# Hybrid transformer stack with recurrent, latent and sparse attention layers on 256 tokens

A Trainium2 kernel in Tile, and a series of changes to it. Each change is traced through the code, then its result is given.

`Builder` collects steps, each with a weight load and matmul code. `flush` writes them out, loading `AHEAD` steps early and running a step's second half one step late. Most weight products take three matmuls over a high and a low float32r part (`mm3`), accumulate mostly in `acc` banks, and are evacuated by the scalar and vector engines into tagged SBUF tiles. In `layer2` the attention pieces are jobs: `at` gives each a due time on `clock`, which counts matmul columns, and every `mm3` calls `poll`, which writes the due jobs between the unit matmuls. `when`, `free` and `z_of` hold a job in `held` until the marks in `S` that it needs exist. Data dependences and tag slots order the engines, and the tiles of one tag are first written in code order.

## The inputs

The reference program's inputs, by name, type and shape:

~~~text
x: float32 [1, 256, 1024]
p: float32 [2, 1, 256, 256]
positions: int32 [1, 256]
norm_gains: float32 [2, 4, 1024]
ffn_w_in: float32 [2, 2, 1024, 5632]
ffn_w_out: float32 [2, 2, 2816, 1024]
ple_w_gate: float32 [2, 1024, 1024]
ple_w_in: float32 [2, 256, 1024]
a_w_in: float32 [1, 1024, 4096]
a_lb_logits: float32 [2, 1024]
a_out_gain: float32 [1, 128]
a_w_out: float32 [1, 1024, 1024]
kv_norm_in: float32 [1024]
kv_w_down: float32 [1024, 320]
kv_latent_norm: float32 [256]
kv_w_up: float32 [256, 4096]
b_w_dq: float32 [1, 1024, 512]
b_q_norm: float32 [1, 512]
b_w_uq: float32 [1, 512, 3072]
b_w_out: float32 [1, 2048, 1024]
final_norm: float32 [1024]
c_2: float32 [1, 1024]
w_ada_2: float32 [2, 1024, 3072]
b_ada_2: float32 [2, 3072]
g_pre_2: float32 [2, 1024]
g_post_2: float32 [2, 1024]
w_in_2: float32 [2, 1024, 3864]
w_out_2: float32 [2, 1024, 1024]
pe_k_2: float32 [2, 32, 64]
pe_v_2: float32 [2, 32, 64]
w_ck1_2: float32 [2, 2048, 64]
w_ck2_2: float32 [2, 64, 64]
w_cv1_2: float32 [2, 2048, 64]
w_cv2_2: float32 [2, 64, 64]
~~~

## The kernel

This version passes the check below. Parts that the changes do not touch are left out, as marked.

~~~python
import math
from contextlib import ExitStack, contextmanager
import numpy as np
import concourse.bass as bass
import concourse.tile as tile
from concourse import bass_isa
from concourse import mybir
from concourse._compat import with_exitstack
F32 = mybir.dt.float32
F32R = mybir.dt.float32r
BF = mybir.dt.bfloat16
I32 = mybir.dt.int32
AF = mybir.ActivationFunctionType
OP = mybir.AluOpType
AX = mybir.AxisListType
D = 1024
FF = 2816
EPS = 1e-6
BIG = 2.0 ** 100
NEGM = -1e30
LAG = 1
AHEAD = 2
HPT = 60
READY, SOFT, TURNED, WINS, NSA, MOBA = 9600, 16000, 4000, 20000, 22000, 11000
AHEAD_OF = 150
INV_FREQ = [
    1065353216, 1061157137, 1058010522, 1054337179, 1050798235, 1047712803, 1043732615, 1040747895,
# ... lines 28 to 30 left out
C_DIST, C_DISTC, C_OKC, C_INVF, C_SGN, C_ID, C_MASK, C_COLS = (
# ... lines 32 to 55 left out
class Step:
    __slots__ = ("load", "tok", "joint", "first", "grp")
    def __init__(self, load, tok, joint, first, grp):
        self.load, self.tok, self.joint, self.first, self.grp = load, tok, joint, first, grp
class Builder:
    def __init__(self, ctx, tc, a, stop=None):
        self.tc, self.nc, self.a, self.stop = tc, tc.nc, a, stop
        pool = lambda n, b, **k: ctx.enter_context(tc.tile_pool(name=n, bufs=b, **k))
# ... lines 64 to 83 left out
    def t4(self, dt=F32, name="t4"):
        return self.t4p.tile([128, 1024], dt, name=name, tag="t4")
    def t4v(self, k, dt=F32, name="t4"):
        return self.t4(dt, name).rearrange("p (k n) -> p k n", k=k)
    def t4hl(self, name):
        return [self.t4v(4, F32R, name) for _ in range(2)]
    def t2(self, dt=F32, name="t2"):
        return self.t2p.tile([128, 512], dt, name=name, tag="t2")
    def t1(self, dt=F32, name="t1"):
        return self.t1p.tile([128, 256], dt, name=name, tag="t1")
    def prob(self):
        return self.pp.tile([128, 416], F32, name="P", tag="P")
    def small(self, n, name="sm"):
        return self.smallp.tile([128, 16], F32, name=name, tag="sm")[:, :n]
    def acc(self):
        return self.accp.tile([128, 512], F32, name="acc", tag="acc")
    def att(self):
        return self.attp.tile([128, 512], F32, name="att", tag="att")
    def tr(self):
        return self.attp.tile([128, 512], F32, name="tr", tag="att")
    def unit(self, parts, nk, n, order=None, spare=False, pool=False):
        nc = self.nc
        raw = self.rawp.tile([128, 2048], F32, name="raw", tag="raw")[:, :nk * n].rearrange("p (k n) -> p k n", k=nk)
        for view, ap in parts:
            nc.sync.dma_start(out=view(raw), in_=ap)
        if self.then:
            self.then()
            self.then = None
        per = max(1, 1024 // n)
        out = []
        for k in range(0, nk, per):
            m = min(per, nk - k)
            hl = [p.tile([128, 1024], F32R, name=g, tag=g)[:, :m * n].rearrange("p (k n) -> p k n", k=m)
                  for p, g in (((self.t4p, "t4"),) * 2 if spare else ((self.whip, "whi"), (self.wlop, "wlo")))]
            for src, dst in order or [(lambda r: r,) * 2]:
                x = src(raw[:, k:k + m])
                nc.scalar.copy(out=dst(hl[0]), in_=x)
                (nc.gpsimd if pool else nc.vector).tensor_tensor(out=dst(hl[1]), in0=x, in1=dst(hl[0]), op=OP.subtract)
            out += [[x[:, i] for x in hl] for i in range(m)]
        return out
    def kunit(self, w, k0, nk, c0, n, **how):
        ap = w[k0 * 128:(k0 + nk) * 128, c0:c0 + n].rearrange("(k p) n -> p k n", p=128)
        return self.unit([(lambda r: r, ap)], nk, n, **how)
    @staticmethod
    def cols(w, s):
        return [x[:, s] for x in w]
    def mm3(self, out, l, r, first, last):
        self.poll()
        self.clock += 3 * (r[0].free_size() + 32)
        for i, (x, y) in enumerate(((0, 0), (0, 1), (1, 0))):
            self.nc.tensor.matmul(out, lhsT=l[x], rhs=r[y], start=first and i == 0, stop=last and i == 2)
    def mm(self, out, l, r, start=True, stop=True):
        self.clock += 4 * r.free_size() * max(l.shape[0], 64) * max(l.free_size(), 64) // 128 ** 2
        self.nc.tensor.matmul(out, lhsT=l, rhs=r, start=start, stop=stop)
    def add(self, load=None, tok=None, joint=None, first=None):
        self.steps.append(Step(load, tok, joint, first, self.grp))
    @contextmanager
    def group(self, on=True):
        self.ngrp += 1
        keep, self.grp = self.grp, self.ngrp if on else self.grp
        yield
        self.grp = keep
    def later(self, fn, age=1):
        self.dq.append([age, fn])
    def at(self, cols, fn):
        self.njobs += 1
        self.jobs.append((self.clock + cols, self.njobs, fn))
    def paced(self, cols, space, fn):
        t = max(cols, self.pace - self.clock)
        self.at(t, fn)
        self.pace = self.clock + t + space
    def when(self, cond, fn):
        if cond():
            fn()
        else:
            self.held.append((cond, fn))
    def run_job(self):
        job = min(self.jobs, key=lambda j: j[:2])
        self.jobs.remove(job)
        keep, self.inside = self.inside, True
        job[2]()
        self.inside = keep
    def wake(self):
        due = [h for h in self.held if h[0]()]
        self.held = [h for h in self.held if h not in due]
        for _, fn in due:
            self.at(0, fn)
    def poll(self):
        if self.inside:
            return
        self.wake()
        while self.jobs and min(j[0] for j in self.jobs) <= self.clock:
            self.run_job()
            self.wake()
    def until(self, done):
        while not done():
            self.run_job()
            self.wake()
    def event(self):
        due = [d for d in self.dq if d[0] <= 0]
        self.dq = [[d[0] - 1, d[1]] for d in self.dq if d[0] > 0]
        for _, fn in due:
            fn()
    def weave(self, main, extra):
        keep, self.steps = self.steps, []
# ... lines 189 to 194 left out
        for i, m in enumerate(ms):
            self.steps.append(m)
            while k < len(es) and (k + 1) * n <= (i + 1) * len(es) + n // 2:
                self.steps.append(es[k])
                k += 1
    def flush(self):
        st, W, wait = self.steps, {}, []
        n = len(st)
        def load(j):
            if j < n:
                W[j] = st[j].load() if st[j].load else None
        begun = set()
        def begin(j, t):
            if st[j].first and (j, t) not in begun:
                begun.add((j, t))
                st[j].first(t)
# ... lines 211 to 222 left out
        for i in range(n):
# ... lines 224 to 228 left out
            load(i + AHEAD)
            wait.append(i)
            last = g is not None and (i + 1 == n or st[i + 1].grp != g)
            while wait and (last or len(wait) > LAG) and (last or g is None or st[wait[0]].grp != g):
                if last and len(wait) == 1 and i + 1 < n:
                    begin(i + 1, 0)
                second()
        while wait:
            second()
        while self.dq:
# ... lines 239 to 241 left out
    def setup(self):
        nc, a, const = self.nc, self.a, self.const
        self.idt = const.tile([128, 128], F32, name="idt")
        nc.scalar.dma_start(out=self.idt, in_=a["consts"][:, C_ID:C_ID + 128])
        self.X = [const.tile([128, D], F32, name=f"X{t}") for t in range(2)]
        self.half = const.tile([128, 16], F32, name="half")
# ... lines 248 to 250 left out
        self.hT = [const.tile([128, 8, 256], F32R, name=f"hT{s}") for s in range(2)]
# ... lines 252 to 257 left out
    def setup_rest(self):
        nc, a = self.nc, self.a
        self.C = self.const.tile([128, C_ID], F32, name="C")
# ... lines 261 to 266 left out
    def columns(self, name, rows):
# ... lines 268 to 276 left out
        self.gc[name] = self.const.tile([128, o], F32, name=name)
        nc.vector.tensor_copy(out=self.gc[name], in_=ps)
    def gcol(self, n, i=0, k=1):
        name, o = self.go[n]
        return self.gc[name][:, o + i:o + i + k]
    def stat(self, t, g, ss):
        junk = self.junkp.tile([128, 512], BF, name="junk", tag="junk")
        self.nc.scalar.activation(out=junk, in_=self.X[t][:, g * 512:(g + 1) * 512], func=AF.Square, scale=D ** -0.5,
                                  accum_out=ss[:, g:g + 1])
    def after(self, t, g, nxt):
# ... lines 287 to 319 left out
        if nxt == "final":
            self.later(lambda: nc.gpsimd.tensor_scalar(out=X, in0=X, scalar1=r, scalar2=1.0, op0=OP.mult, op1=OP.mult))
    def rsqrt(self, ss, w=1):
        nc = self.nc
        ms, r = self.small(w, "ms"), self.small(w, "rstd")
        if isinstance(ss, tuple):
            nc.vector.tensor_scalar(out=ms, in0=ss[0], scalar1=ss[1], scalar2=EPS, op0=OP.add, op1=OP.add)
        else:
            nc.vector.tensor_scalar(out=ms, in0=ss, scalar1=EPS, scalar2=None, op0=OP.add)
        nc.gpsimd.tensor_tensor(out=r, in0=ms, in1=self.half[:, :w], op=OP.pow)
        return r
    def rstd(self, src, n):
        junk, ss = self.junkp.tile([128, 512], BF, name="junk", tag="junk"), self.small(1, "ss")
        self.nc.scalar.activation(out=junk[:, :n], in_=src, func=AF.Square, scale=n ** -0.5, accum_out=ss)
        return self.rsqrt(ss)
    def put_T(self, t, src, nk, outs, shift=None):
        nc = self.nc
        for g in range(0, nk, 4):
# ... lines 338 to 341 left out
            for gains, dst in outs:
                h = self.h32p.tile([128, 512], F32, name="h32", tag="h32").rearrange("p (k n) -> p k n", k=4)[:, :m]
# ... lines 344 to 351 left out
    def hT_dst(self, g):
        return [x[:, g:g + 4] for x in self.hT]
    def split(self, src, dst):
        self.nc.scalar.copy(out=dst[0], in_=src)
        self.nc.vector.tensor_tensor(out=dst[1], in0=src, in1=dst[0], op=OP.subtract)
# ... lines 357 to 360 left out
    def tsl(self, v, k, t):
        return [x[:, k, t * 128:(t + 1) * 128] for x in v]
    def ffn(self, l, j, nxt, r=None):
# ... lines 364 to 366 left out
        S = {} if r is None else r
        def aT(k, t):
            return self.tsl(S["aT", k // 4], k % 4, t)
        def first(t):
            S["r", t] = self.norm(t, gains)
# ... lines 372 to 378 left out
        for c in range(6):
            n = 512 if c < 5 else 256
            nk = 1024 // n
            for k0 in range(0, 8, nk):
                def load(c=c, k0=k0, n=n, nk=nk):
                    parts = []
                    for g in range(2):
# ... lines 386 to 408 left out
    def residual(self, f, nxt="plain"):
        def fin(t, ps):
            X = self.X[t]
# ... lines 412 to 420 left out
    def out_proj(self, nk, load, aT, fin, last=2):
        S = {}
        for kp in range(nk // 2):
            def tok(t, w, kp=kp):
                if kp == 0:
                    S[t] = [self.acc() for _ in range(2)]
                end = kp == nk // 2 - 1
                for g, k in ((0, 0), (0, 1), (1, 0), (1, 1)) if end else ((0, 0), (1, 0), (0, 1), (1, 1)):
                    self.mm3(S[t][g], aT(kp * 2 + k, t), self.cols(w[k], slice(g * 512, (g + 1) * 512)),
                                 kp == 0 and k == 0, end and k == 1)
                if end:
                    with self.tc.high_priority(offset=60):
                        fin(t, S[t])
            if kp == nk // 2 - last:
                self.ngrp += 1
            keep, self.grp = self.grp, self.ngrp if kp >= nk // 2 - last else self.grp
            self.add(lambda kp=kp: load(kp), tok)
            self.grp = keep
    def act_gemm(self, w, c0, n, fin, first=None, K=8, h=None, **how):
        S = {}
        h = h or (lambda k, t: self.tsl(self.hT, k, t))
        per = min(K, 2048 // n)
        k0 = 0
        while k0 < K:
            nk = min(per, K - k0)
            def tok(t, wt, k0=k0, nk=nk):
                if k0 == 0:
                    S[t] = self.acc()
                for k in range(nk):
                    self.mm3(S[t][:, :n], h(k0 + k, t), wt[k],
                             k0 + k == 0, k0 + k == K - 1)
                if k0 + nk == K:
                    with self.tc.high_priority(offset=60):
                        fin(t, S[t])
            self.add(lambda k0=k0, nk=nk: self.kunit(w, k0, nk, c0, n, **how), tok,
                     first=first if k0 == 0 else None)
            k0 += nk
    def ple(self, l, nxt):
        nc, a = self.nc, self.a
        S = {}
# ... lines 461 to 475 left out
        def tok_in(t, w):
            S["in", t] = self.t4(name="pin")
            ps = [self.acc() for _ in range(2)]
            for g in range(2):
# ... lines 480 to 482 left out
                nc.scalar.copy(out=S["in", t][:, s], in_=ps[g])
        def fin(g):
            def f(t, ps):
                s = slice(g * 512, (g + 1) * 512)
# ... lines 487 to 492 left out
        def first(t):
            S["r", t] = self.norm(t, gains)
# ... lines 495 to 498 left out
    def lower_bounds(self):
        nc = self.nc
        lb = self.lb = self.const.tile([128, 24], F32, name="lb")
# ... lines 502 to 512 left out
    def hgrn(self):
        nc, a = self.nc, self.a
        w = a["a_w_in"][0]
        S = {"v": {}, "sg": {}, "fqk": {}, "og": {}}
# ... lines 517 to 527 left out
        def fin_g(hg):
# ... lines 529 to 532 left out
            return f
        def feat(hg, h2, kind):
            def joint(wt):
                if kind == "f" and h2 == 0:
                    S["fqk"][hg] = [self.t4v(4, name=n) for n in ("F", "q", "k")]
                fqk = S["fqk"][hg]
                ps = self.acc()
                for i in range(2):
                    for k in range(8):
                        self.mm3(ps[:, i * 256:(i + 1) * 256], self.cols(wt[k], slice(i * 128, (i + 1) * 128)),
                                 [x[:, k] for x in self.hT], k == 0, k == 7)
                psv = ps.rearrange("p (h n) -> p h n", h=2)
                hs = slice(2 * h2, 2 * h2 + 2)
                if kind == "q":
                    nc.scalar.activation(out=fqk[1][:, hs], in_=psv, func=AF.Copy, scale=128.0 ** -0.5)
                    return
                nc.scalar.activation(out=fqk[0][:, hs], in_=psv, func=AF.Sigmoid)
                nc.scalar.activation(out=fqk[2][:, hs], in_=psv, func=AF.Sigmoid, scale=-1.0)
                lb = self.lb
                for i in range(2):
                    h = hg * 4 + 2 * h2 + i
                    nc.vector.tensor_scalar(out=fqk[0][:, 2 * h2 + i], in0=fqk[0][:, 2 * h2 + i],
                                            scalar1=lb[:, 8 + h:9 + h], scalar2=lb[:, h:h + 1],
                                            op0=OP.mult, op1=OP.add)
                    nc.vector.tensor_scalar(out=fqk[2][:, 2 * h2 + i], in0=fqk[2][:, 2 * h2 + i],
                                            scalar1=lb[:, 8 + h:9 + h], scalar2=None, op0=OP.mult)
            return joint
        def chain(hg):
            fqk = S["fqk"][hg]
            F, A, B = (x.rearrange("p h n -> p (h n)") for x in fqk)
# ... lines 563 to 584 left out
            T = F
            coarse = {}
            for lev, m in enumerate((1, 2, 4, 8, 16, 32, 64)):
# ... lines 588 to 612 left out
                if m < 64:
                    T2 = self.t2(name="T")[:, :nb]
                    nc.vector.tensor_tensor(out=T2, in0=Tv[:, :, 0], in1=Tv[:, :, 1], op=OP.mult)
                    T = T2
# ... lines 617 to 664 left out
    def rope_tables(self):
# ... lines 666 to 675 left out
        for name, turn in (("cosT", 0.25), ("sinT", 0.0)):
            n, r = self.t2(name="turns")[:, :256], const.tile([128, 256], F32, name=name)
# ... lines 678 to 690 left out
        self.cosT, self.sinT = tabs
    def rope(self, ps, scale, dst):
        nc = self.nc
        q, w = self.t1(name="rope0"), self.t1(name="rope1")
# ... lines 695 to 700 left out
    def shared_kv(self):
        nc, a, const = self.nc, self.a, self.const
        S = {}
        kvT = {}
        self.ckvT = [const.tile([128, 2, 256], F32R, name=f"ckvT{s}") for s in range(2)]
        self.krT = const.tile([128, 256], F32, name="krT")
# ... lines 707 to 710 left out
        def first(t):
            S["r", t] = self.norm(t, self.gcol("norm_gains", 32, 8), more=[(self.gcol("kv_norm_in", 0, 8), dst)])
        def fin(t, ps):
            c = self.t2(name="ckv")
            nc.scalar.activation(out=c[:, :320], in_=ps[:, :320], func=AF.Copy, scale=S["r", t])
# ... lines 716 to 720 left out
        def put(t, c):
            self.put_T(t, c, 2, [(self.gcol("kv_latent_norm", 0, 2), lambda g: self.ckvT)])
            if t == 1:
                pt = self.tr()[:, :256]
                for u in range(2):
                    nc.tensor.transpose(pt[:, u * 128:(u + 1) * 128], S["c", u][:, 256:384], self.idt)
                self.rope(pt, 1.0, self.krT)
        with self.group():
            self.act_gemm(a["kv_w_down"], 0, 320, fin, first=first, h=lambda k, t: self.tsl(kvT[k // 4 * 4], k % 4, t))
        return S
    def exps(self, ps, bias, P, rs, more=0):
        nc = self.nc
        mx = self.small(2, "mx")
        for t, s in enumerate((slice(0, 128), slice(128, 384))):
            o = s.start + (t + 1) * more
            nc.vector.tensor_tensor_reduce(out=P[:, s], in0=ps[:, o:o + s.stop - s.start], in1=bias[:, s], scale=-1.0,
                                           scalar=3e38, op0=OP.add, op1=OP.min, accum_out=mx[:, t:t + 1])
            nc.scalar.activation(out=P[:, s], in_=P[:, s], func=AF.Exp, scale=-1.0, bias=mx[:, t:t + 1],
                                 accum_out=rs[:, t:t + 1])
    def scaled(self, P, r):
        for t, s in enumerate((slice(0, 128), slice(128, 384))):
            self.nc.gpsimd.tensor_scalar(out=P[:, s], in0=P[:, s], scalar1=r[:, t:t + 1], scalar2=1.0, op0=OP.mult,
                                         op1=OP.mult)
    def softmax(self, ps, bias):
        P, rs, ri = self.prob()[:, :384], self.small(2, "rs"), self.small(2, "ri")
        self.exps(ps, bias, P, rs)
        self.nc.vector.reciprocal(out=ri, in_=rs)
        self.scaled(P, ri)
        return P
    def pT_of(self, P):
        nc = self.nc
        self.clock += 3 * 256
        pt = self.tr()[:, :384]
        for k in range(3):
            nc.tensor.transpose(pt[:, k * 128:(k + 1) * 128], P[:, k * 128:(k + 1) * 128], self.idt)
        PT = self.ptp.tile([128, 384], F32, name="PT", tag="PT")
        nc.vector.tensor_copy(out=PT, in_=pt)
        return PT
    def mla(self):
        nc, a = self.nc, self.a
        S = {}
        gains = self.gcol("norm_gains", 32 + 8, 8)
        cqT = [x[:, 0:4] for x in self.hT]
        def make_mask(_):
            cmask = S["mask"] = self.t4(name="cmask")[:, :384]
            nc.vector.tensor_scalar(out=cmask, in0=self.C[:, C_DIST:C_DIST + 384], scalar1=1e6, scalar2=NEGM,
                                    op0=OP.is_gt, op1=OP.mult)
        def first(t):
            S["r", t] = self.norm(t, gains)
        def fin_dq(t, ps):
            c = self.t2(name="cq")
            nc.scalar.activation(out=c, in_=ps, func=AF.Copy, scale=S["r", t])
            r = self.rstd(c, 512)
            nc.vector.tensor_scalar(out=c, in0=c, scalar1=r, scalar2=None, op0=OP.mult)
            self.later(lambda: self.put_T(t, c, 4, [(self.gcol("b_q_norm", 0, 4), lambda g: cqT)]))
        scale = 192.0 ** -0.5
        def kv_up(g):
            def tok(t, w):
                if t == 0:
                    S["V", g] = self.t4(name="V").rearrange("p (t n) -> p t n", t=2)
                ps = self.acc()
                for k in range(2):
                    self.mm3(ps.rearrange("p (h n) -> p h n", h=4), self.tsl(self.ckvT, k, t),
                             [x.rearrange("p (h c n) -> p h c n", h=4, c=2)[:, :, 1] for x in w[k]], k == 0, k == 1)
                nc.vector.tensor_copy(out=S["V", g][:, t], in_=ps)
            def joint(w):
                KT = S["K", g] = self.t4(name="KT").rearrange("p (h n) -> p h n", h=4)
                for h2 in range(2):
                    ps = self.acc()
                    for i in range(2):
                        for k in range(2):
                            c = (2 * h2 + i) * 256
                            self.mm3(ps[:, i * 256:(i + 1) * 256], self.cols(w[k], slice(c, c + 128)),
                                     [x[:, k] for x in self.ckvT], k == 0, k == 1)
                    nc.vector.tensor_copy(out=KT[:, 2 * h2:2 * h2 + 2], in_=ps.rearrange("p (h n) -> p h n", h=2))
            return tok, joint
        def load_q(c0):
            src = lambda r: r.rearrange("p k (h n) -> p k h n", h=2)
            order = [(lambda r: src(r)[:, :, :, 0:128], lambda r: src(r[:, :, 0:256])),
# ... lines 800 to 803 left out
            def joint(w):
                qT = self.t2(name="qT").rearrange("p (h n) -> p h n", h=2)
                ps = self.acc()
                for i in range(2):
                    for k in range(4):
                        self.mm3(ps[:, i * 256:(i + 1) * 256], self.cols(w[k], slice(i * 128, i * 128 + 128)),
                                 [x[:, k] for x in cqT], k == 0, k == 3)
                nc.scalar.activation(out=qT, in_=ps.rearrange("p (h n) -> p h n", h=2), func=AF.Copy, scale=scale)
                pr = self.acc()[:, :256]
                for k in range(4):
                    self.mm3(pr, self.cols(w[k], slice(256, 384)), [x[:, k] for x in cqT], k == 0, k == 3)
                qr = self.t1(name="qr")
                self.rope(pr, scale, qr)
                self.at(READY, lambda: attend(g, h2, qT, qr))
            return joint
        def attend(g, h2, qT, qr):
            KT, V = S["K", g], S["V", g]
# ... lines 821 to 828 left out
            with self.tc.high_priority(offset=AHEAD_OF):
                P = [self.softmax(p, S["mask"]) for p in ps]
            PT = []
            def turn():
                PT.extend(self.pT_of(p) for p in P)
                self.at(TURNED, out)
            def out():
                po = self.att().rearrange("p (h n) -> p h n", h=2)
                for i in range(2):
                    vs = slice((2 * h2 + i) * 128, (2 * h2 + i + 1) * 128)
                    self.mm(po[:, i], V[:, 0, vs], PT[i][:, 0:256], True, False)
                    self.mm(po[:, i, 128:], V[:, 1, vs], PT[i][:, 256:384], False, True)
                if h2 == 0:
                    S["o", g] = self.t4hl("oT")
                self.split(po, [x[:, 2 * h2:2 * h2 + 2] for x in S["o", g]])
                S["done", g * 2 + h2] = True
            self.at(SOFT, turn)
        def up(g):
            tok, joint = kv_up(g)
            self.add(lambda: self.kunit(a["kv_w_up"], 0, 2, g * 1024, 1024), tok, joint)
# ... lines 849 to 862 left out
    def ada_start(self):
        self.cs = self.const.tile([128, 8], F32, name="cs")
        self.nc.scalar.activation(out=self.cs, in_=self.gcol("c_2", 0, 8), func=AF.Silu)
        self.mod = {}
    def ada(self, l):
        nc, a = self.nc, self.a
        S = {}
        w = a["w_ada_2"][l]
        def load(c, kp):
# ... lines 872 to 877 left out
            raw = self.rawp.tile([128, 2048], F32, name="raw", tag="raw")
# ... lines 879 to 881 left out
        def joint(c, kp):
            def f(raw):
                s = S["acc"][c]
                for k in range(2):
                    nc.vector.scalar_tensor_tensor(out=s, in0=raw[:, k * 1024:(k + 1) * 1024],
                                                   scalar=self.cs[:, kp * 2 + k:kp * 2 + k + 1], in1=s,
                                                   op0=OP.mult, op1=OP.add)
            return f
        def total(c):
            tot = self.t4(name="tot")
            nc.gpsimd.partition_all_reduce(tot, S["acc"][c], 128, bass_isa.ReduceOp.add)
            if c == 2:
                GP = self.t4(name="GP")
# ... lines 895 to 898 left out
            col = S["col", c] = self.modp.tile([128, 8], F32, name=f"col{c}", tag=f"col{c}")
# ... lines 900 to 910 left out
    def bias(self, slope):
        b = self.biasp.tile([128, 416], F32, name="bias", tag="bias")[:, :414]
        self.nc.gpsimd.tensor_scalar(out=b, in0=self.C[:, C_DIST:C_DIST + 414], scalar1=-(2.0 ** -(slope + 1)),
                                     scalar2=1.0, op0=OP.mult, op1=OP.mult)
        return b
# ... lines 916 to 919 left out
    def layer2(self, l):
        nc, a = self.nc, self.a
        w, w_out = a["w_in_2"][l], a["w_out_2"][l]
        S = {}
# ... lines 924 to 927 left out
        def fin_vm(t, ps):
            if t == 0:
                S["vm"] = self.t4(name="vm").rearrange("p (t n) -> p t n", t=2)
            nc.vector.tensor_copy(out=S["vm"][:, t], in_=ps)
        self.ngrp += 1
        self.grp = self.ngrp
        self.act_gemm(w, 1024, 512, fin_vm, first=first)
        self.grp = None
        self.add(lambda: load_cmp(), None, lambda wt: cmp(wt))
        for k0, nk in ((0, 3), (3, 3), (6, 2)):
            def tok(t, wt, k0=k0, nk=nk):
                if k0 == 0:
                    S["vv", t] = self.acc()
                for k in range(nk):
                    self.mm3(S["vv", t][:, :304].rearrange("p (b n) -> p b n", b=2), self.tsl(self.hT, k0 + k, t),
                             [bass.AP(tensor=x.tensor, offset=x[:, 128:].offset, ap=[list(x.ap[0]), [256, 2], [1, 152]])
                              for x in wt[k]], k0 + k == 0, k0 + k == 7)
                if k0 == 6:
                    vv = S["v", t] = self.t2(name="vsw")
                    nc.vector.tensor_copy(out=vv[:, :304], in_=S["vv", t][:, :304])
                    gt = S["gt", t] = self.miscp.tile([128, 24], F32, name="gates", tag=f"gates{t}")
                    nc.scalar.activation(out=gt, in_=S["vv", t][:, 280:304], func=AF.Exp, scale=-1.0)
                    nc.vector.tensor_scalar(out=gt, in0=gt, scalar1=1.0, scalar2=None, op0=OP.add)
                    nc.vector.reciprocal(out=gt, in_=gt)
            def joint(wt, k0=k0, nk=nk):
                if k0 == 0:
                    S["kk"] = [self.att() for _ in range(2)]
                for k in range(nk):
                    for i in range(2):
                        self.mm3(S["kk"][i][:, :256], self.cols(wt[k], slice(i * 256, i * 256 + 128)),
                                 [x[:, k0 + k] for x in self.hT], k0 + k == 0, k0 + k == 7)
                if k0 == 6:
                    for i in range(2):
                        nc.scalar.copy(out=S["keys"][i][:, -256:], in_=S["kk"][i][:, :256])
            self.add(lambda k0=k0, nk=nk: self.kunit(w, k0, nk, 2816, 536), tok, joint)
        def two(wt):
            ps = self.acc()
            for i in range(2):
                for k in range(8):
                    self.mm3(ps[:, i * 256:(i + 1) * 256], self.cols(wt[k], slice(i * 128, (i + 1) * 128)),
                             [x[:, k] for x in self.hT], k == 0, k == 7)
            return ps.rearrange("p (h n) -> p h n", h=2)
        def pair_unit(c0):
            parts, order = [], []
            for g in range(2):
                parts.append((lambda r, g=g: r[:, :, g * 128:(g + 1) * 128],
                              w[:, c0 + g * 256:c0 + g * 256 + 128].rearrange("(k p) n -> p k n", p=128)))
                order.append((lambda r, g=g: r[:, :, g * 128:(g + 1) * 128].rearrange("p k (i n) -> p k i n", i=2),
                              lambda r, g=g: r.rearrange("p k (i g n) -> p k i g n", g=2, i=2)[:, :, :, g]))
            return self.unit(parts, 8, 256, order)
        def load_cmp():
            S["w1"] = []
            w2 = S["w2"] = self.miscp.tile([128, 128], F32, name="w2", tag="w2")
            for b, (n1, n2) in enumerate((("w_ck1_2", "w_ck2_2"), ("w_cv1_2", "w_cv2_2"))):
                w1 = self.t4(name="w1").rearrange("p (j n) -> p j n", j=16)
                nc.scalar.dma_start(out=w1, in_=a[n1][l].rearrange("(j p) n -> p j n", p=128))
                S["w1"].append(w1)
                for i in range(2):
                    nc.scalar.dma_start(out=w2[b * 64:(b + 1) * 64, i * 64:(i + 1) * 64], in_=a[n2][l])
            keys = self.t4(name="keys")
            S["keys"] = keys[:, :271], keys[:, 512:768]
            return self.kunit(w, 0, 8, 2560, 256)
        def cmp(wt):
            ps = two(wt)
            wins = []
            for b, pe in enumerate(("pe_k_2", "pe_v_2")):
                KD = self.t4(name="KD")[:, :514].rearrange("p (g n) -> p g n", g=2)
                for g in range(2):
                    src = ps[g * 64:(g + 1) * 64, b]
                    nc.scalar.copy(out=KD[0:64, g, 1:257], in_=src)
                    nc.scalar.copy(out=KD[64:128, g, 0:256], in_=src)
                kv = KD[:, :, 1:257].rearrange("p g (i j two) -> p g i j two", i=16, two=2)[:, :, :, :, 0]
                W = self.t2(name="win").rearrange("p (a j g i) -> p a j g i", a=2, j=8, g=2)
                for h in range(2):
                    for g in range(2):
                        nc.vector.tensor_tensor(
                            out=W[:, h, :, g].rearrange("p j i -> p i j"), in0=kv[:, g],
                            in1=self.gcol(pe, l * 16 + 8 * h, 8)[:, None, :].to_broadcast([128, 16, 8]), op=OP.add)
                wins.append(W)
            self.at(WINS, lambda: hidden(wins))
        rows = [slice(b * 64, (b + 1) * 64) for b in range(2)]
        def hidden(wins):
# ... lines 1010 to 1015 left out
            u, z = [self.miscp.tile([128, 30], F32, name=n, tag=n) for n in ("gu", "gz")]
# ... lines 1017 to 1022 left out
            nc.vector.tensor_tensor(out=z, in0=z, in1=u, op=OP.mult)
            self.at(TURNED, lambda: keys_of(z))
        def keys_of(z):
            pc = self.tr()
            w2 = S["w2"]
            self.mm(pc[:, :30], w2[0:64], z[0:64])
            for g, r in enumerate(rows):
                nc.vector.tensor_copy(out=S["keys"][0][r, :15], in_=pc[r, g * 15:(g + 1) * 15])
            pv = self.tr()
            for g in range(2):
                self.mm(pv[:15, g * 64:(g + 1) * 64], z[64:128, g * 15:(g + 1) * 15], w2[64:128, 0:64])
            vc = self.miscp.tile([16, 128], F32, name="vcmp", tag="vcmp")
            nc.vector.tensor_copy(out=vc[:15], in_=pv[:15, :128])
            S["cmp"] = vc
        def feat(name, h2, fn):
            def joint(wt):
                ps = two(wt)
                if h2 == 0:
                    fm[name] = self.t4v(4, name=name)
                fn(fm[name][:, 2 * h2:2 * h2 + 2], ps)
                S[name, h2] = True
            return joint
        def ev_q(o, ps):
            nc.scalar.activation(out=o, in_=ps, func=AF.Copy, scale=0.125)
        def ev_k(o, ps):
            nc.vector.tensor_copy(out=o, in_=ps)
        def ev_z(o, ps):
            nc.scalar.activation(out=o, in_=ps, func=AF.Exp, scale=-1.0)
            nc.vector.tensor_scalar(out=o, in0=o, scalar1=1.0, scalar2=None, op0=OP.add)
            nc.vector.reciprocal(out=o, in_=o)
            nc.vector.tensor_tensor(out=o, in0=ps, in1=o, op=OP.mult)
        def put_y(k, po, z):
            if ("y", k // 4) not in S:
                S["y", k // 4] = self.t4hl("yT")
            y = self.t1(name="y32")
            nc.vector.tensor_tensor(out=y, in0=po, in1=z, op=OP.mult)
            self.split(y, [x[:, k % 4] for x in S["y", k // 4]])
            S["done", k] = True
        def z_of(k):
            prev = {4: None, 0: 7}.get(k, k - 1)
            return (("zn", "zm")[k < 4], k % 4 // 2) in S and (prev is None or ("done", prev) in S)
        def free(k):
            need = {4: "cmp", 0: ("done", 7), 1: ("done", 7)}.get(k, ("done", k - 1 if k > 4 else k - 2))
            return need in S
        def moba(i):
            q, k = fm["qm"], fm["km"]
            PT = []
            ps = [self.att()[:, :384] for _ in rows]
            self.scores(ps, [q[r, i] for r in rows], [k[r, i] for r in rows])
            with self.tc.high_priority(offset=AHEAD_OF):
                P = [self.softmax(ps[h], self.bias(2 * i + h)) for h in range(2)]
            vs = [slice((2 * i + h) * 64, (2 * i + h + 1) * 64) for h in range(2)]
            def turn():
                if not z_of(i):
                    self.held.append((lambda: z_of(i), turn))
                    return
                PT.extend(self.pT_of(p) for p in P)
                S["turned", i] = True
                self.at(TURNED, out)
            def out():
                po = self.att()[:, :256]
                for h, r in enumerate(rows):
                    self.mm(po[r], S["vm"][:, 0, vs[h]], PT[h][:, 0:256], True, False)
                for h, r in enumerate(rows):
                    self.mm(po[r, 128:], S["vm"][:, 1, vs[h]], PT[h][:, 256:384], False, True)
                put_y(i, po, fm["zm"][:, i])
            self.at(SOFT, turn)
        def nsa(i):
            q = fm["qn"]
            vc = S["cmp"]
            bias = [self.bias(4 * g + i) for g in range(2)]
            rs, ri = [[self.small(6, n) for _ in rows] for n in ("rs6", "ri6")]
            Ps = [[self.prob() for _ in range(2)] for _ in rows]
            Pcs = [P[0][:, 384:414].rearrange("p (t n) -> p t n", t=2) for P in Ps]
            for b in range(2):
                ps = [self.att() for _ in rows]
                more = 15 * (b == 0)
                self.scores(ps, [q[r, i] for r in rows], [S["keys"][b][r] for r in rows], more)
                with self.tc.high_priority(offset=AHEAD_OF):
                    if b == 0:
# ... lines 1103 to 1113 left out
            with self.tc.high_priority(offset=AHEAD_OF):
                for g in range(2):
                    nc.vector.reciprocal(out=ri[g], in_=rs[g])
                    nc.vector.tensor_tensor(out=ri[g][:, 4:6], in0=ri[g][:, 4:6], in1=self.C[:, C_OKC:C_OKC + 2],
                                            op=OP.mult)
                    rv = ri[g].rearrange("p (b t) -> p b t", t=2)
                    for t in range(2):
                        gt = S["gt", t][:, (4 * g + i) * 3:(4 * g + i) * 3 + 3]
                        nc.vector.tensor_tensor(out=rv[:, 0:2, t], in0=rv[:, 0:2, t], in1=gt[:, 1:3], op=OP.mult)
                        nc.vector.tensor_tensor(out=rv[:, 2:3, t], in0=rv[:, 2:3, t], in1=gt[:, 0:1], op=OP.mult)
                    for b in range(2):
                        self.scaled(Ps[g][b], ri[g][:, 2 * b:2 * b + 2])
                    nc.vector.tensor_tensor(out=Pcs[g], in0=Pcs[g], in1=ri[g][:, 4:6, None].to_broadcast([128, 2, 15]),
                                            op=OP.mult)
            O = {}
            def turn(b):
                if not z_of(4 + i):
                    self.held.append((lambda: z_of(4 + i), lambda: turn(b)))
                    return
                O[b] = [self.pT_of(Ps[g][b]) for g in range(2)]
                if b == 0:
                    pt = self.tr()[:15].rearrange("p (g n) -> p g n", g=2)
                    for g in range(2):
                        for t in range(2):
                            nc.tensor.transpose(pt[:, g, t * 128:(t + 1) * 128], Pcs[g][:, t], self.idt)
                    O["c"] = self.t2(name="PTc").rearrange("p (g n) -> p g n", g=2)[:15]
                    nc.scalar.copy(out=O["c"], in_=pt)
                self.at(TURNED, lambda: out(b))
            def out(b):
                if b == 0:
                    O["po"] = self.att()[:, :256]
                po, PT = O["po"], O[b]
                vs = [slice(b * 152 + g * 64, b * 152 + (g + 1) * 64) for g in range(2)]
                for g, r in enumerate(rows):
                    self.mm(po[r], S["v", 0][:, vs[g]], PT[g][:, 0:256], b == 0, False)
                for g, r in enumerate(rows):
                    self.mm(po[r, 128:], S["v", 1][:, vs[g]], PT[g][:, 256:384], False, False)
                if b == 0:
                    turn(1)
                    return
                for g, r in enumerate(rows):
                    self.mm(po[r], vc[:15, r], O["c"][:, g], False, True)
                put_y(4 + i, po, fm["zn"][:, i])
            self.at(2 * SOFT, lambda: turn(0))
        def unit(nm, h2):
            c0, ev = dict(qn=(2048, ev_q), zn=(3352, ev_z), qm=(0, ev_q), km=(512, ev_k), zm=(1536, ev_z))[nm]
            if nm[1] == "n":
                load = lambda: pair_unit(c0 + h2 * 128)
            else:
                load = lambda: self.kunit(w, 0, 8, c0 + h2 * 256, 256)
            self.add(load, None, feat(nm, h2, ev))
        def attentions(fn, h2, space):
            def begin(i):
                return lambda: self.when(lambda: free(i + 4 * (fn is nsa)), lambda: fn(i))
            self.add(None, None, lambda _: [self.paced(READY, space, begin(2 * h2 + i)) for i in range(2)])
        unit("qn", 0)
        attentions(nsa, 0, NSA)
        unit("qn", 1)
        attentions(nsa, 1, NSA)
        unit("zn", 0)
        unit("qm", 0)
        unit("km", 0)
        attentions(moba, 0, MOBA)
        unit("zn", 1)
        unit("qm", 1)
        unit("km", 1)
        attentions(moba, 1, MOBA)
        unit("zm", 0)
        unit("zm", 1)
        def load_out(kp):
            if kp < 2:
                parts = []
                for g in range(2):
                    o = 512 + g * 256 + kp * 128
                    parts.append((lambda r, g=g: r[g * 64:(g + 1) * 64], w_out[o:o + 128].rearrange("(k p) n -> p k n", p=64)))
                return self.unit(parts, 2, D)
            return self.kunit(w_out, kp * 2 - 4, 2, 0, D, spare=True)
        def fin(t, ps):
            ss, z = self.small(2, "ssy"), []
            for g in range(2):
                junk = self.junkp.tile([128, 512], BF, name="junk", tag="junk")
                nc.scalar.activation(out=junk, in_=ps[g], func=AF.Square, scale=D ** -0.5, accum_out=ss[:, g:g + 1])
                if g:
                    r = self.rsqrt((ss[:, 0:1], ss[:, 1:2]))
                z.append(self.t2(name="z"))
                nc.vector.tensor_tensor(out=z[g], in0=ps[g], in1=self.mod[l][2][:, g * 512:(g + 1) * 512], op=OP.mult)
            for g in range(2):
                X = self.X[t][:, g * 512:(g + 1) * 512]
                nc.vector.scalar_tensor_tensor(out=X, in0=z[g], scalar=r, in1=X, op0=OP.mult, op1=OP.add)
                self.after(t, g, "out" if l else "pre")
        def yT(k, t):
            self.until(lambda: ("done", (k + 4) % 8) in S)
            return self.tsl(S["y", 1 - k // 4], k % 4, t)
        self.out_proj(8, load_out, yT, fin, 3)
@with_exitstack
def kernel_body(ctx, tc, a, out, stop=None):
    b = Builder(ctx, tc, a, stop)
    b.out = out
    nc = tc.nc
    def done(name):
        if stop != name:
            return False
        b.flush()
        for t in range(2 if stop != "b1" else 0):
            nc.sync.dma_start(out=out[0, t * 128:(t + 1) * 128], in_=b.X[t])
        return True
    late = lambda f: (lambda: b.add(None, None, lambda _: f()))
    b.weave(lambda: b.ffn(0, 0, "pre"), lambda: [late(f)() for f in (b.setup_rest, b.lower_bounds)])
    if done("ffn00"):
        return
    b.hgrn()
    if done("mix0"):
        return
    b.weave(lambda: b.ffn(0, 1, "plain"), late(b.rope_tables))
    if done("ffn01"):
        return
    b.ple(0, "plain")
    if done("ple0"):
        return
    r = b.shared_kv()
    b.add(None, None, lambda _: b.ada_start())
    b.weave(lambda: b.ffn(1, 0, "plain", r), lambda: b.ada(0))
    if done("ffn10"):
        return
    b.mla()
    if done("mix1"):
        return
    b.weave(lambda: b.ffn(1, 1, "plain"), lambda: b.ada(1))
    b.ple(1, "final")
    if done("ple1"):
        return
    b.layer2(0)
    if done("b0"):
        return
    b.layer2(1)
    b.flush()
_INS = ['x', 'p', 'positions', 'norm_gains', 'ffn_w_in', 'ffn_w_out', 'ple_w_gate', 'ple_w_in', 'a_w_in',
# ... lines 1251 to 1253 left out
def kernel(**inputs):
# ... lines 1255 to 1261 left out
    for name, v in arrays.items():
        a[name[3:-5]] = nc.dram_tensor(name, v.shape, mybir.dt.from_np(v.dtype), kind="ExternalInput").ap()
    out = nc.dram_tensor("out_0_dram", (1, 256, D), F32, kind="ExternalOutput").ap()
# ... lines 1265 to 1269 left out
~~~

## The check

Each version is built for the chip and then run in the instruction-level simulator with its race detector on. The run must end, and the outputs must be finite and agree with the reference within bounds. A version can fail by a data race (a PSUM bank conflict among them), a semaphore race, a deadlock, NaN or inf, wrong values, a read of memory that it has not written, or a refusal by the build. The simulator fills memory that was never written with NaN and refuses most reads of bytes that still belong to an earlier tile. Tile gives a tile its slot at its first write; tiles of one tag take their slots in the order in which the code first writes them, while other ready work may be reordered; a deadlock over slots is found when the kernel is built.

## Change 1, to the kernel above

~~~diff
--- before.py
+++ after.py
@@ -152,33 +152,25 @@
         t = max(cols, self.pace - self.clock)
         self.at(t, fn)
         self.pace = self.clock + t + space
-    def when(self, cond, fn):
-        if cond():
-            fn()
-        else:
-            self.held.append((cond, fn))
     def run_job(self):
         job = min(self.jobs, key=lambda j: j[:2])
         self.jobs.remove(job)
         keep, self.inside = self.inside, True
         job[2]()
         self.inside = keep
-    def wake(self):
-        due = [h for h in self.held if h[0]()]
-        self.held = [h for h in self.held if h not in due]
-        for _, fn in due:
-            self.at(0, fn)
     def poll(self):
-        if self.inside:
-            return
-        self.wake()
-        while self.jobs and min(j[0] for j in self.jobs) <= self.clock:
+        if not self.inside:
+            due = [f for c, f in self.held if c()]
+            self.held = [h for h in self.held if not h[0]()]
+            for f in due:
+                self.at(0, f)
+        while not self.inside and self.jobs and min(j[0] for j in self.jobs) <= self.clock:
             self.run_job()
-            self.wake()
     def until(self, done):
         while not done():
+            if not self.jobs:
+                self.poll()
             self.run_job()
-            self.wake()
     def event(self):
         due = [d for d in self.dq if d[0] <= 0]
         self.dq = [[d[0] - 1, d[1]] for d in self.dq if d[0] > 0]
@@ -1058,13 +1050,8 @@
             nc.vector.tensor_tensor(out=y, in0=po, in1=z, op=OP.mult)
             self.split(y, [x[:, k % 4] for x in S["y", k // 4]])
             S["done", k] = True
-        def z_of(k):
-            prev = {4: None, 0: 7}.get(k, k - 1)
-            return (("zn", "zm")[k < 4], k % 4 // 2) in S and (prev is None or ("done", prev) in S)
-        def free(k):
-            need = {4: "cmp", 0: ("done", 7), 1: ("done", 7)}.get(k, ("done", k - 1 if k > 4 else k - 2))
-            return need in S
         def moba(i):
+            self.until(lambda: ("turned", 7 if i < 2 else i - 2) in S)
             q, k = fm["qm"], fm["km"]
             PT = []
             ps = [self.att()[:, :384] for _ in rows]
@@ -1073,13 +1060,13 @@
                 P = [self.softmax(ps[h], self.bias(2 * i + h)) for h in range(2)]
             vs = [slice((2 * i + h) * 64, (2 * i + h + 1) * 64) for h in range(2)]
             def turn():
-                if not z_of(i):
-                    self.held.append((lambda: z_of(i), turn))
-                    return
                 PT.extend(self.pT_of(p) for p in P)
                 S["turned", i] = True
                 self.at(TURNED, out)
             def out():
+                if ("zm", i // 2) not in S:
+                    self.held.append((lambda: ("zm", i // 2) in S, out))
+                    return
                 po = self.att()[:, :256]
                 for h, r in enumerate(rows):
                     self.mm(po[r], S["vm"][:, 0, vs[h]], PT[h][:, 0:256], True, False)
@@ -1088,6 +1075,7 @@
                 put_y(i, po, fm["zm"][:, i])
             self.at(SOFT, turn)
         def nsa(i):
+            self.until(lambda: "cmp" in S and (i == 0 or ("turned", 3 + i) in S))
             q = fm["qn"]
             vc = S["cmp"]
             bias = [self.bias(4 * g + i) for g in range(2)]
@@ -1127,9 +1115,6 @@
                                             op=OP.mult)
             O = {}
             def turn(b):
-                if not z_of(4 + i):
-                    self.held.append((lambda: z_of(4 + i), lambda: turn(b)))
-                    return
                 O[b] = [self.pT_of(Ps[g][b]) for g in range(2)]
                 if b == 0:
                     pt = self.tr()[:15].rearrange("p (g n) -> p g n", g=2)
@@ -1140,6 +1125,9 @@
                     nc.scalar.copy(out=O["c"], in_=pt)
                 self.at(TURNED, lambda: out(b))
             def out(b):
+                if b and ("zn", i // 2) not in S:
+                    self.held.append((lambda: ("zn", i // 2) in S, lambda: out(b)))
+                    return
                 if b == 0:
                     O["po"] = self.att()[:, :256]
                 po, PT = O["po"], O[b]
@@ -1150,6 +1138,7 @@
                     self.mm(po[r, 128:], S["v", 1][:, vs[g]], PT[g][:, 256:384], False, False)
                 if b == 0:
                     turn(1)
+                    S["turned", 4 + i] = True
                     return
                 for g, r in enumerate(rows):
                     self.mm(po[r], vc[:15, r], O["c"][:, g], False, True)
@@ -1163,9 +1152,7 @@
                 load = lambda: self.kunit(w, 0, 8, c0 + h2 * 256, 256)
             self.add(load, None, feat(nm, h2, ev))
         def attentions(fn, h2, space):
-            def begin(i):
-                return lambda: self.when(lambda: free(i + 4 * (fn is nsa)), lambda: fn(i))
-            self.add(None, None, lambda _: [self.paced(READY, space, begin(2 * h2 + i)) for i in range(2)])
+            self.add(None, None, lambda _: [self.paced(READY, space, lambda i=i: fn(2 * h2 + i)) for i in range(2)])
         unit("qn", 0)
         attentions(nsa, 0, NSA)
         unit("qn", 1)
~~~

Attention starts no longer wait through `when`, `free` and `z_of`; `moba` and `nsa` call `until` on `turned` and `cmp`, and only `out` parks in `held` until its gate half exists. Two things are to be checked: whether `until`, called inside a job, always finds a job that leads to its condition, and whether the `PT` and `att` slots kept by a parked `out` are never needed before its gate is written.

`nsa` ends with `self.at(2 * SOFT, lambda: turn(0))`, due 32,000 columns ahead, and `paced` sets the next start 22,000 behind. `nsa(0)` finds the `cmp` mark: `keys_of` is due 24,000 columns after the compression step, and the key/value steps and `unit("qn", 0)` alone spend over 40,000. When `nsa(1)` to `nsa(3)` wait, the predecessor's `turn(0)` is in `jobs`; it queues `out(0)`, which `if b and` never parks and which sets the awaited mark. `moba(1)`, due 11,000 after `moba(0)`, runs inside its wait for `nsa(3)`, and its own `until` runs that `turn(0)`. `moba(2)` and `moba(3)` need the `turn` of `moba(0)` and `moba(1)`, queued or done. In `out_proj`, outside a job, `until` calls `self.poll()` once `jobs` is empty, and that serves `held`.

A gate unit runs `two`, which takes `self.acc()`, weights and `t4`, neither `PT` nor `att`, so parked outputs cannot stop their gates. `unit("zn", 1)` precedes `unit("zm", 0)`, so the `nsa` outputs come first in tag `t1` and free both `po` banks. Two `tr` tiles of `moba(0)` may wait for the `PT` of `moba(1)`; the other two `att` banks serve the next scores and each `po`.

Verdict: it passes the check.

Result: the version passed the check.

## Change 2, on top of change 1

This one passes the check and is taken as given; a later change starts from it.

~~~diff
--- before.py
+++ after.py
@@ -21,7 +21,7 @@
 LAG = 1
 AHEAD = 2
 HPT = 60
-READY, SOFT, TURNED, WINS, NSA, MOBA = 9600, 16000, 4000, 20000, 22000, 11000
+READY, SOFT, TURNED, WINS, NSA, MOBA = 9600, 16000, 4000, 20000, 26000, 14000
 AHEAD_OF = 150
 INV_FREQ = [
     1065353216, 1061157137, 1058010522, 1054337179, 1050798235, 1047712803, 1043732615, 1040747895,
@@ -731,8 +731,7 @@
                                  accum_out=rs[:, t:t + 1])
     def scaled(self, P, r):
         for t, s in enumerate((slice(0, 128), slice(128, 384))):
-            self.nc.gpsimd.tensor_scalar(out=P[:, s], in0=P[:, s], scalar1=r[:, t:t + 1], scalar2=1.0, op0=OP.mult,
-                                         op1=OP.mult)
+            self.nc.vector.tensor_scalar(out=P[:, s], in0=P[:, s], scalar1=r[:, t:t + 1], scalar2=None, op0=OP.mult)
     def softmax(self, ps, bias):
         P, rs, ri = self.prob()[:, :384], self.small(2, "rs"), self.small(2, "ri")
         self.exps(ps, bias, P, rs)
@@ -746,7 +745,7 @@
         for k in range(3):
             nc.tensor.transpose(pt[:, k * 128:(k + 1) * 128], P[:, k * 128:(k + 1) * 128], self.idt)
         PT = self.ptp.tile([128, 384], F32, name="PT", tag="PT")
-        nc.vector.tensor_copy(out=PT, in_=pt)
+        nc.scalar.copy(out=PT, in_=pt)
         return PT
     def mla(self):
         nc, a = self.nc, self.a
@@ -938,9 +937,7 @@
                     vv = S["v", t] = self.t2(name="vsw")
                     nc.vector.tensor_copy(out=vv[:, :304], in_=S["vv", t][:, :304])
                     gt = S["gt", t] = self.miscp.tile([128, 24], F32, name="gates", tag=f"gates{t}")
-                    nc.scalar.activation(out=gt, in_=S["vv", t][:, 280:304], func=AF.Exp, scale=-1.0)
-                    nc.vector.tensor_scalar(out=gt, in0=gt, scalar1=1.0, scalar2=None, op0=OP.add)
-                    nc.vector.reciprocal(out=gt, in_=gt)
+                    nc.scalar.activation(out=gt, in_=S["vv", t][:, 280:304], func=AF.Sigmoid)
             def joint(wt, k0=k0, nk=nk):
                 if k0 == 0:
                     S["kk"] = [self.att() for _ in range(2)]
@@ -1039,12 +1036,9 @@
         def ev_k(o, ps):
             nc.vector.tensor_copy(out=o, in_=ps)
         def ev_z(o, ps):
-            nc.scalar.activation(out=o, in_=ps, func=AF.Exp, scale=-1.0)
-            nc.vector.tensor_scalar(out=o, in0=o, scalar1=1.0, scalar2=None, op0=OP.add)
-            nc.vector.reciprocal(out=o, in_=o)
-            nc.vector.tensor_tensor(out=o, in0=ps, in1=o, op=OP.mult)
+            nc.scalar.activation(out=o, in_=ps, func=AF.Silu)
         def put_y(k, po, z):
-            if ("y", k // 4) not in S:
+            if k % 4 == 0:
                 S["y", k // 4] = self.t4hl("yT")
             y = self.t1(name="y32")
             nc.vector.tensor_tensor(out=y, in0=po, in1=z, op=OP.mult)
@@ -1162,10 +1156,10 @@
         unit("km", 0)
         attentions(moba, 0, MOBA)
         unit("zn", 1)
+        unit("zm", 0)
         unit("qm", 1)
         unit("km", 1)
         attentions(moba, 1, MOBA)
-        unit("zm", 0)
         unit("zm", 1)
         def load_out(kp):
             if kp < 2:
@@ -1180,10 +1174,9 @@
             for g in range(2):
                 junk = self.junkp.tile([128, 512], BF, name="junk", tag="junk")
                 nc.scalar.activation(out=junk, in_=ps[g], func=AF.Square, scale=D ** -0.5, accum_out=ss[:, g:g + 1])
-                if g:
-                    r = self.rsqrt((ss[:, 0:1], ss[:, 1:2]))
                 z.append(self.t2(name="z"))
                 nc.vector.tensor_tensor(out=z[g], in0=ps[g], in1=self.mod[l][2][:, g * 512:(g + 1) * 512], op=OP.mult)
+            r = self.rsqrt((ss[:, 0:1], ss[:, 1:2]))
             for g in range(2):
                 X = self.X[t][:, g * 512:(g + 1) * 512]
                 nc.vector.scalar_tensor_tensor(out=X, in0=z[g], scalar=r, in1=X, op0=OP.mult, op1=OP.add)
~~~

## Change 3, to the kernel above

~~~diff
--- before.py
+++ after.py
@@ -1163,9 +1163,7 @@
                 load = lambda: self.kunit(w, 0, 8, c0 + h2 * 256, 256)
             self.add(load, None, feat(nm, h2, ev))
         def attentions(fn, h2, space):
-            def begin(i):
-                return lambda: self.when(lambda: free(i + 4 * (fn is nsa)), lambda: fn(i))
-            self.add(None, None, lambda _: [self.paced(READY, space, begin(2 * h2 + i)) for i in range(2)])
+            self.add(None, None, lambda _: [self.paced(READY, space, lambda i=i: fn(2 * h2 + i)) for i in range(2)])
         unit("qn", 0)
         attentions(nsa, 0, NSA)
         unit("qn", 1)
@@ -1175,6 +1173,7 @@
         unit("km", 0)
         attentions(moba, 0, MOBA)
         unit("zn", 1)
+        unit("zm", 0)
         unit("qm", 1)
         unit("km", 1)
         attentions(moba, 1, MOBA)
~~~

Attentions start directly at their paced time instead of through `when` and `free`, and a further unit for half 0 of `zm` is added ahead of the second `qm` unit. Two things are to be checked: whether the `P` slots that `fn(i)` writes are released by transposes that do not wait behind those writes, and whether a `t4` slot is free for `zm` at its earlier first write.

`Ps = [[self.prob() for _ in range(2)] for _ in rows]` gives `nsa(0)` four `P` tiles, as many as `free` let live at once, and they stay held until the transposes of its `turn(0)` and `turn(1)`. `turn(0)` is queued 32,000 columns ahead, while `paced` starts `nsa(1)` after 22,000. With `free` out of the path, the code of `nsa(1)` stands before that `turn(0)`.

`nsa(1)` writes scores into four `att` tiles, two for each `b`. They read only `qn` and `keys`, so they run and fill the tag: by the Trainium skill's "PSUM — Partial Sum Buffer" there are eight banks, each tile fills one, and `out_proj` keeps four `acc` tiles. `exps` frees a score tile only by writing a `P` of `nsa(1)`, and a tag sized for those four has no slot left beside `nsa(0)`'s. Their release needs transposes into `self.tr()`, a fifth tile of tag `att`. `P` waits for `att`, and `att` for `P`; the two `bias` tiles stay held by the same `exps`.

The added `unit("zm", 0)` is written after `attentions(moba, 0, MOBA)`, behind this circle, so its `t4` slot decides nothing.

Verdict: it deadlocks.

Result: the version deadlocked.

~~~text
DeadlockException: Deadlock detected!
Tile bias_10572 (needed by I-10573, InstTensorScalarPtr from kernel.py::913) is waiting for a slot of tag 'bias' (without tag= or offset=, a tile's tag is its name) of pool 'bias' (bufs=2); all of that tag's slots are held by bias_10393, bias_10395.
Tile P_10401 (needed by I-10412, InstCustomDveAnt from kernel.py::1106) is waiting for a slot of tag 'P' (without tag= or offset=, a tile's tag is its name) of pool 'P' (bufs=4); all of that tag's slots are held by P_10229, P_10230, P_10231, P_10232.
Tile tr_10508 (needed by I-10509, InstMatmult from kernel.py::755) is waiting for a slot of tag 'att' of pool 'att' (bufs=4); all of that tag's slots are held by att_10405, att_10406, att_10431, att_10432.
[cut]
~~~

## Change 4, on top of change 2

~~~diff
--- before.py
+++ after.py
@@ -1058,9 +1058,6 @@
                 S["turned", i] = True
                 self.at(TURNED, out)
             def out():
-                if ("zm", i // 2) not in S:
-                    self.held.append((lambda: ("zm", i // 2) in S, out))
-                    return
                 po = self.att()[:, :256]
                 for h, r in enumerate(rows):
                     self.mm(po[r], S["vm"][:, 0, vs[h]], PT[h][:, 0:256], True, False)
~~~

The test in `moba`'s `out` that parked it in `held` until its half of `zm` existed is removed; the `zn` test in `nsa` stays. Two things are to be checked: whether each `moba` `out` is run only after the unit that writes its half of `fm["zm"]`, and whether `put_y(0)` still allocates `S["y", 0]` before any other `moba` output uses it.

Take the clock at `attentions(nsa, 0, NSA)` as zero; a unit is 16 `mm3` of 864 columns, 13,824. `paced` starts `nsa(0)` at 9,600 and later ones 26,000 apart, so `moba(0)` starts at 113,600, and `SOFT` and `TURNED` put its `out` past 133,600. Half 0 of `zm` is the sixth unit, 82,944 columns, and jobs add under 40,000 by its end. `moba(2)` and `moba(3)` are queued after that unit with `out` at least 29,600 off; `unit("zm", 1)`, the next step, ends after the first half of `out_proj`'s first step, 6,528, its own 13,824 and one start's scores. No `until` runs a `moba` output before its gate: `moba(3)` waits for an earlier `turn`, and `out_proj` asks for `("done", 0)` only in its third unit.

The removed test was thus never true, and dropping it moves no job. `nsa(3)` starts at the first poll past 87,600: four units, 11 `mm3`, three starts of 3,192, two waits of 4,608 and two last outputs of 2,048 make 87,688. Its `turn(0)` falls due 32,000 columns after start work of 7,800, at 127,488, while `moba(1)` is due at 127,600. `moba(0)` therefore leaves its wait first, its `turn` and `out` are queued first, and `put_y(0)` allocates `S["y", 0]`.

Verdict: it passes the check.

Result: the version passed the check.
